# A change to a kernel

A Trainium2 kernel in raw Bass. Each change is traced through the code before it is run; then its result is given, and at the end why.

## The inputs

From the reference program:

~~~python
D_MODEL = 1024
BATCH = 1
SEQ = 256
DEPTH = 2
HEAD_DIM = 64
BLOCK = 128
LRU_WIDTH = D_MODEL // 2
LRU_BLOCKS = 8
LRU_BLOCK = LRU_WIDTH // LRU_BLOCKS
CONV_WIDTH = 4
LRU_C = 8.0
FOX_HEADS = (D_MODEL // 2) // HEAD_DIM
DIL_HEADS = (D_MODEL // 2) // HEAD_DIM
DIL_PATTERN = ((128, 1), (512, 4), (2048, 16))
SWA_Q_HEADS = (D_MODEL // 2) // HEAD_DIM
SWA_KV_HEADS = 2
SWA_WINDOW = 128
MEM_LEN = 256
XA_HEADS = 4
XA_HEAD_DIM = D_MODEL // XA_HEADS
D_FF = 4 * D_MODEL
ROPE_THETA = 10000.0
EPS = 1e-6
N_EVEN = (DEPTH + 1) // 2
N_ODD = DEPTH // 2
FOX_W = FOX_HEADS * HEAD_DIM
DIL_W = DIL_HEADS * HEAD_DIM
SWA_QW = SWA_Q_HEADS * HEAD_DIM
SWA_KW = SWA_KV_HEADS * HEAD_DIM
AB_IN = 2 * LRU_WIDTH + 3 * FOX_W + FOX_HEADS
AB_MIX = LRU_WIDTH + FOX_W
CD_IN = 3 * DIL_W + SWA_QW + 2 * SWA_KW
CD_MIX = DIL_W + SWA_QW
DEPTH_2 = 1
GRID_W = 64
N_Q_HEADS = 8
N_KV_HEADS = 2
ATTN_WIDTH = N_Q_HEADS * HEAD_DIM
KV_WIDTH = N_KV_HEADS * HEAD_DIM
Q_BLOCK = 128
DN_HEADS = 8
def setup_inputs(seed=0):
    out = dict(first_inputs(seed))
    for name, value in second_inputs(seed + 1).items():
        if name != "x":
            out[name + "_2"] = value
    return out
def setup_inputs(seed=0):
    import zlib
    import numpy as np
    out = dict(_drawn_inputs(seed))
    spreads = {}
    factors = {'lru_b_a': 8.0,
     'lru_b_i': 3.425,
     'cd_sink': 8.0,
     'xa_norm': 3.073,
     'b_ada_2': 5.005,
     'norm1_w_2': 3.358,
     'q_norm_w_2': 8.0,
     'k_norm_w_2': 8.0,
     'dn_norm_w_2': 7.719,
     'norm2_w_2': 3.332}
    for name, (base, spread) in spreads.items():
        noise = np.random.default_rng([zlib.crc32(name.encode()), seed]).standard_normal(out[name].shape)
        drawn = base * np.exp(spread * noise) if base else spread * noise
        out[name] = __import__('jax').numpy.asarray(drawn.astype(out[name].dtype))
    for name, factor in factors.items():
        out[name] = (out[name] * factor).astype(out[name].dtype)
    return out
~~~

## The kernel

This version passes the check below. Parts that the changes do not touch are left out, as marked.

~~~python
import math
from contextlib import ExitStack
import numpy as np
import concourse.bass as bass
from concourse import mybir
F32 = mybir.dt.float32
ALU = mybir.AluOpType
ACT = mybir.ActivationFunctionType
AX = mybir.AxisListType
P = 128
S = 256
D = 1024
DC = D // P
TT = S // P
# ... lines 15 to 38 left out
for _name, _n in (("ones", P), ("eps", 1), ("ident", P), ("rot2", P),
                  ("cum", 2 * P), ("cos2", S), ("sin2", S), ("neg", 2 * P), ("slot", CAP), ("ehd", DC * 16),
                  ("rot1", P), ("cos1", S), ("sin1", S), ("m_fox", 2 * S), ("m_dil", 2 * S), ("m_swa", 2 * S)):
# ... lines 42 to 44 left out
def constants():
# ... lines 46 to 63 left out
    put("rot1", rotation(64))
# ... lines 65 to 70 left out
    put("cos1", np.cos(ang))
    put("sin1", np.sin(ang))
# ... lines 73 to 93 left out
def dense_units(a):
# ... lines 95 to 98 left out
    def matrix(w, n=D, c0=0):
        for c in range(c0, c0 + n, 512):
            unit(w, 0, D, c, min(512, c0 + n - c))
    matrix(a["ab_w_in"], 2560)
    matrix(a["ab_w_out"])
    for layer in range(2):
        if layer:
# ... lines 106 to 113 stand in the diff
            if i in ADA_AFTER:
                ada_units[len(units)] = len(ada_units)
                unit(a["w_ada_2"], 0, D, 512 * (len(ada_units) - 1), 512)
        for c in range(0, D, 512):
            for r in range(0, FF, D):
                unit(a["mlp_w_down"][layer], r, D, c, 512)
    for c0 in (1280, 768, 0):
        unit(a["w_in_2"], 0, D, c0, 512)
    unit(a["w_kv_2"], 0, D, 0, 384)
    for c0 in (1792, 2304):
        unit(a["w_in_2"], 0, D, c0, 512)
    gates_at = len(units)
    unit(a["w_in_2"], 0, D, 2848, 512)
    unit(a["w_in_2"], 0, D, 3360, 512)
    for c0 in (3872, 4384):
        unit(a["w_in_2"], 0, D, c0, 512)
    unit(a["w_attn_up_2"], 0, 512, 0, D)
    unit(a["w_dn_up_2"], 0, 512, 0, D)
    matrix(a["w_o_2"])
    return units, ada_units, gates_at
def program(nc, a, out, plan):
    ctx = ExitStack()
    with ctx:
# ... lines 137 to 141 left out
        xTt, hTt, side = sb("xT", DC * S), sb("hT", DC * S), sb("side", 2080)
        cols, cons, small_w = sb("cols", NCOL), sb("cons", NCON), sb("small_w", 64 + 256 + 128)
        arena, lru_w_, rtp = sb("arena", 13104), sb("lru_w", 1024), sb("root_pairs", 1024)
        more, rt, rs, sml = sb("more", 1280), sb("root", S), sb("rstd", S), sb("sml", 760)
        pb = ctx.enter_context(nc.psum_tensor("pb", [P, 8, 512], F32))
        def view(t, at, *shape):
            v = t[:, at:at + math.prod(shape)]
            if len(shape) == 2:
                return v.rearrange("p (a b) -> p a b", a=shape[0])
            if len(shape) == 3:
                return v.rearrange("p (a b c) -> p a b c", a=shape[0], b=shape[1])
            return v
# ... lines 154 to 156 left out
        def con(name, *shape):
            return view(cons, CONS[name][0], *(shape or (CONS[name][1],)))
        ident, ones, eps = con("ident"), con("ones"), con("eps")
        cum, neg = con("cum", 2, P), con("neg", 2, P)
        ehd = con("ehd", DC, 16)
        LATE = CONS["rot1"][0]
        w_f, w_ba, w_rt = view(small_w, 0, DC, 8), view(small_w, 64, DC, 32), view(small_w, 320, DC, NE)
        xT, hT, memT = view(xTt, 0, DC, S), view(hTt, 0, DC, S), view(side, 0, DC, S)
        qT, kT, vt, yT = (view(arena, 2048 * i, *((2, 1024) if i == 2 else (DC, S))) for i in range(4))
        sm, pr, pT = view(arena, 8192, 2, 2, S), view(arena, 9216, 2, 2, S), view(arena, 10240, 2, 512)
        sq = view(arena, 8192, DC, S)
        mn = yT
        up, uc = view(side, 0, 4, 259), view(side, 1040, 4, S)
        gt = view(arena, 6144, 4, S)
        lru_w = view(lru_w_, 0, 8, P)
        l_r, l_i, l_a = view(side, 0, 4, S), view(arena, 8192, 4, S), view(arena, 9216, 4, S)
        l_g = view(lru_w_, 0, 4, S)
# ... lines 174 to 180 stand in the diff
        dz = view(arena, 6144, 4, S)
        tA, tB = view(arena, 7168, 4, S), view(arena, 8192, 4, S)
        cth, dzt = view(arena, 5120, 4, S), view(more, 0, 4, S)
        gq, gk, gv = view(side, 0, 4, S), view(arena, 3072, 2, S), view(arena, 3584, 2, P)
        ra2, rb2 = view(arena, 4096, 2, S), view(arena, 4608, 2, S)
        gaT, d_o = view(side, 1024, 4, S), view(side, 0, 4, S)
        ktok, vtok = view(arena, 9216, 2, 512), view(arena, 10240, 2, 512)
        sqk, gsq, gksq = view(arena, 7168, DC, S), view(lru_w_, 0, 4, S), view(rtp, 0, 2, S)
        s_A, s_L, s_R, s_tmp = arena[:, 7168:8192], arena[:, 8192:9216], arena[:, 11312:12336], arena[:, 3840:4096]
        s_RT = s_A
        Tc, T64 = view(arena, 12336, 16, NB), view(arena, 5120, 16, 2 * NB)
        Xc, X6c = view(rtp, 0, 16, NB), view(lru_w_, 0, 16, 2 * NB)
        d_qg, d_kg = view(cons, LATE, 8, P), view(cons, LATE + 1024, 8, P)
        d_kd, d_S = view(arena, 4096, 2, 8, HD), view(arena, 11312, 2, 8, HD)
        d_vf, d_vs, d_v2 = view(more, 0, 2, 8, HD), view(arena, 7168, 2, 8, HD), view(arena, 8192, 2, 8, HD)
        osq = view(arena, 8192, 4, S)
        dnT = view(arena, 3072, 4, S)
        h2t, xe = view(arena, 0, 2, 1024), view(arena, 2048, DC, 512)
        rw = [arena[0:NE, 6144 + S * i:6144 + S * (i + 1)] for i in range(4)]
        Ph, Pq = view(arena, 10240, 2, 512), view(side, 1024, 2, 2 * P)
        tg, hg = view(arena, 7168, 2, S), view(arena, 7680, 2, S)
        hgT, yq, PGq = view(arena, 8192, 2, 2, P), view(arena, 8704, 2, S), view(arena, 9216, 2, S)
        sat = [0]
        def small(*shape):
            v = view(sml, sat[0], *shape)
# ... lines 206 to 224 left out
        d_LT, d_AT, d_TT = (view(ring, i * UNIT, 2, 16, P) for i in (LSLOT, ASLOT, TSLOT))
# ... lines 226 to 235 left out
        for e in range(NE):
            for j in range(NU):
                units.append((a["w_experts"][NU * e + j], D, 512))
                slot_of.append(ESLOT[j])
        nth = [slot_of[:u + 1].count(slot_of[u]) for u in range(len(units))]
        sga, sgd = view(ring, GSLOT * UNIT, DC, S), view(ring, GSLOT * UNIT + DC * S, DC, S)
# ... lines 242 to 252 left out
        rot_ready = sem("rotated")
# ... lines 254 to 270 left out
        one_ready, tt_zero, t64_zero, solved = sem("identity"), sem("diagonals_zeroed"), sem("wide_zeroed"), sem("solved")
# ... lines 272 to 278 left out
        STAGES = [("fox", 8), ("xa0", 4), ("dil", 8), ("swa", 8), ("xa1", 4), ("gqa", 8)]
        HEADS = dict(STAGES)
        FIRST_HEAD = {}
        for _s, _h in STAGES:
# ... lines 283 to 288 stand in the diff
            return 8 * (h % 2) + 2 * (h // 2)
        def rows_of(g, n=NB):
            return slice(n * g, n * g + n)
        def copied(eng, *names):
            for name in names:
                b, _, use = fillings[name]
                eng.wait_ge(freed[b], use)
        def outs(stage):
            step = 1 if stage in WIDE else 2
            return [f"o{FIRST_HEAD[stage] + h}" for h in range(0, HEADS[stage], step)]
# ... lines 299 to 303 left out
        def _(pe):
            at, bank, norms, hs = [0], [0], [0], [0]
            def fill(name, b=None):
                if b is None:
# ... lines 308 to 314 left out
            def mark(ins, name, complete=True, u=None):
                b, _, use = fillings[name]
                marks[b] += 1
                ins.then_inc(filled[b], 1)
                if complete:
                    fillings[name] = (b, marks[b], use)
                if u is not None:
                    unit_read[u] = (b, marks[b])
            def take():
                while at[0] in ada_units:
                    at[0] += 1
                u = at[0]
                at[0] += 1
                pe.wait_ge(loaded[slot_of[u]], 16 * nth[u])
                return slot_ap(u), u
            def mm(o, l, r, st, sp):
                return nc.tensor.matmul(o, l, r, start=st, stop=sp)
# ... lines 332 to 335 left out
            def columns(tag, rhs, kc=DC, ready=None):
                w, u = take()
                nt = w.shape[2] // P
                for b in range(0, nt, 2):
                    ps = fill(f"{tag}{b // 2}")
                    for j in range(2):
                        for k in range(kc):
                            if ready is not None and b == 0 and j == 0:
                                ready(k)
                            last = mm(ps[:, j * S:(j + 1) * S], w[:, k, (b + j) * P:(b + j + 1) * P],
                                      rhs[:, k, :], k == 0, k == kc - 1)
                    mark(last, f"{tag}{b // 2}", u=u if b + 2 >= nt else None)
            def rows(tag, lhs, w, u, c0, n):
                for t in range(TT):
                    ps = fill(f"{tag}{t}")
                    for k in range(DC):
                        last = mm(ps[:, 0:n], lhs[:, k, t * P:(t + 1) * P], w[:, k, c0:c0 + n], k == 0, k == DC - 1)
                    mark(last, f"{tag}{t}", u=u if t == TT - 1 else None)
            def twice(tag, w):
                for g in range(2):
                    ps = fill(f"{tag}{g}")
                    for k in range(DC):
                        last = mm(ps[:, 0:S], w[:, k, g * P:(g + 1) * P], hT[:, k, :], k == 0, k == DC - 1)
                    mark(last, f"{tag}{g}")
            def norm(tag, sq=sq):
                ps = fill(f"norm_{tag}")
                for c in range(DC):
                    pe.wait_ge(norm_sq, 8 * norms[0] + c + 1)
                    last = mm(ps[:, 0:S], ones, sq[:, c, :], c == 0, c == DC - 1)
# ... lines 365 to 367 left out
            def gates(n, part, parts, b=None):
                if part == 0:
                    if n % 2 == 0:
                        gate_unit[0] = take()
                    gate_unit[1] = fill(f"sg{n // 2}_{n % 2}", b)
                (w, u), ps = gate_unit
                for m in range(2 * DC * part // parts, 2 * DC * (part + 1) // parts):
                    j, k = divmod(m, DC)
                    c = 2 * (n % 2) + j
                    last = mm(ps[:, j * S:(j + 1) * S], w[:, k, c * P:(c + 1) * P], hT[:, k, :], k == 0, k == DC - 1)
                if part == parts - 1:
                    mark(last, f"sg{n // 2}_{n % 2}", u=u if n % 2 else None)
            proj = {}
            def open_projection(tag):
                proj["w"] = [take(), take()]
                proj["tag"] = tag
                proj["banks"] = [fill(f"{tag}{b // 2}_{b % 2}", b) for b in range(4)]
            def project(k, half_=None, first=False, final=False):
                for c in range(DC) if half_ is None else range(4 * half_, 4 * half_ + 4):
                    w, u = proj["w"][c // 4]
                    last = nc.tensor.matmul(proj["banks"][c // 2][:, (c % 2) * S:(c % 2 + 1) * S],
                                            w[:, k, (c % 4) * P:(c % 4 + 1) * P], yT[:, k, :],
# ... lines 390 to 392 left out
            def between_fox(h, part):
                if h < 4:
                    if part == 0:
                        pe.wait_ge(lru_out, h + 1)
                    project(h, part, first=h == 0)
                elif h < 6:
                    copied(pe, f"o{2 * (h - 4)}")
                    project(h, part)
                elif h + part == 7:
                    copied(pe, "o4")
                    project(6, h - 6)
            def between_cd(base, h, part):
                g = base + h
                if g >= 2 and (g + part) % 2 == 1:
                    c = (g - 2) // 2
                    copied(pe, f"o{FIRST_HEAD['dil'] + 2 * c}")
                    project(c, 1 - part, first=c == 0)
            def between_cross(stage, h, part):
                if h and (h > 1 or part):
# ... lines 412 to 418 stand in the diff
                    if wide:
                        return [(qT[:, 2 * h + j, :], kT[:, 2 * h + j, :]) for j in range(2)]
                    if stage in ("fox", "dil"):
                        return [(qT[r, h // 2, :], kT[r, h // 2, :])]
                    if stage == "swa":
                        return [(qT[r, 4 + h // 2, :], kT[r, 4 + h // 4, :])]
                    return [(gq[r, h // 2, :], gk[r, h // 4, :])]
                def values(h, kb):
                    if wide:
                        return [vt[:, kb, 256 * h + P * j:256 * h + P * (j + 1)] for j in range(2)]
                    if stage in ("fox", "dil"):
                        return [vt[:, kb, HD * h:HD * h + HD]]
                    if stage == "swa":
                        return [vt[:, kb, 512 + HD * (h // 4):512 + HD * (h // 4) + HD]]
                    return [gv[:, kb, HD * (h // 4):HD * (h // 4) + HD]]
                def scores(h):
                    n = h0 + h
                    ps = fill(f"s{n}", 4 + n % 2)
                    for qb in range(2):
# ... lines 438 to 440 left out
                        for j, (q, k) in enumerate(ops):
                            last = mm(o, q[:, qb * P:(qb + 1) * P], k[:, 0:nk], j == 0,
                                      j == len(ops) - 1 and stage != "fox")
                        if stage == "fox":
                            last = mm(o, ident[0:8, h:h + 1].broadcast_to([8, P]), cc[:, 0:nk], False, True)
# ... lines 446 to 458 left out
                def weigh(h):
# ... lines 460 to 464 left out
                    for j in range(2 if wide else 1):
                        o = ps[:, j * S:(j + 1) * S] if wide else ps[half(h), 0:S]
                        mm(o, values(h, 0)[j], pT[:, n % 2, 0:S], True, False)
                        lo = P if causal else 0
                        last = mm(o[:, lo:S], values(h, 1)[j], pT[:, n % 2, S:2 * S - lo], False, True)
                    if wide or h % 2:
                        mark(last, f"o{n if wide else n - 1}")
# ... lines 472 to 477 stand in the diff
                    if between is not None:
                        between(h, 0)
# ... lines 480 to 482 left out
                    if stage == "gqa" and h < 6:
                        gates(3 + h // 2, 2 * (h % 2) + 1, 4)
                    if between is not None:
                        between(h, 1)
# ... lines 487 to 489 left out
            def gate_up(e):
                ps = fill(f"gu{e}", e % 2)
                for m in range(4):
                    w, u = take()
                    w = w.rearrange("p (k q n) -> p k q n", k=2, q=4)
                    for k in range(2):
                        for q in range(4):
                            last = mm(ps[quad(q), :], xe[:, 2 * m + k, e * CAP:(e + 1) * CAP], w[:, k, q, :],
                                      m == 0 and k == 0, m == 3 and k == 1)
                    mark(last, f"gu{e}", m == 3, u)
            def turn_gates(e):
                pe.wait_ge(PG_ready, e + 1)
                ps = fill(f"pg{e}", 2)
                for t in range(TT):
# ... lines 504 to 511 left out
            def down(e):
                copied(pe, f"ht{e}")
                ps = fill(f"dn{e}", 3)
                for m in range(2):
                    w, u = take()
                    w = w.rearrange("p (f q n) -> p f q n", f=4, q=4)
                    for i in range(4):
                        f = 4 * m + i
                        for q in range(4):
                            last = mm(ps[quad(q), 0:S], hgT[:, e % 2, f % 2, (f // 2) * CAP:(f // 2 + 1) * CAP], w[:, i, q, :],
# ... lines 522 to 534 left out
            ready = chunk_wait(h_ready)
            ps = fill("ab_f")
            for k in range(DC):
                ready(k)
                last = mm(ps[0:8, 0:S], w_f[:, k, :], hT[:, k, :], k == 0, k == DC - 1)
            mark(last, "ab_f")
            columns("ab_u", hT)
            columns("ab_gate", hT)
            pe.wait_ge(lru_w_in, 16)
            pe.wait_ge(late_in, 16)
            for c in range(4):
                pe.wait_ge(uc_ready, c + 1)
                ps = fill(f"lr{c}")
                for j in range(2):
                    last = mm(ps[:, j * S:(j + 1) * S], lru_w[:, 4 * j + c, :], uc[:, c, :], True, True)
# ... lines 550 to 562 stand in the diff
                if layer == 0:
                    norm("mem")
                pe.wait_ge(mn_ready, 8 * (layer + 1))
# ... lines 566 to 582 stand in the diff
                project(7, final=True)
            def modulation(i):
                pe.wait_ge(ada_ready, i + 1)
                ps = fill(f"ada{i}", 4)
                for f in range(4):
                    last = mm(ps[:, f:f + 1], ada_acc[:, i % 4, f * P:(f + 1) * P], ones[:, 0:1], True, True)
                mark(last, f"ada{i}")
            def mlp(layer):
                norm(f"mlp{layer}")
                ready = chunk_wait(h_ready)
                for i in range(8):
                    columns(f"up{layer}_{i}_", hT, ready=ready if i == 0 else None)
                    if i in ADA_TURN:
                        modulation(6 * layer + ADA_TURN.index(i))
                for side_ in range(2):
                    names = [f"dn{layer}_{side_}_{f}" for f in range(4)]
                    banks = [fill(nm, f) for f, nm in enumerate(names)]
                    for g in range(4):
                        w, u = take()
                        for f in range(4):
                            for k in range(DC):
                                if side_ == 0 and f == 0 and k % 2 == 0:
                                    pe.wait_ge(hid_ready, 16 * layer + 4 * g + k // 2 + 1)
                                last = mm(banks[f][:, 0:S], w[:, k, f * P:(f + 1) * P],
# ... lines 607 to 614 left out
            ready = chunk_wait(h_ready)
            def turned(*rs):
                for r in rs:
# ... lines 618 to 644 stand in the diff
            cross(1)
            mlp(1)
            norm("final")
            norm("n1")
            ready = chunk_wait(h_ready)
            ps = fill("ba")
            for t in range(TT):
                for k in range(DC):
                    if t == 0:
                        ready(k)
                    last = mm(ps[:, 32 * t:32 * t + 32], hT[:, k, t * P:(t + 1) * P], w_ba[:, k, :], k == 0, k == DC - 1)
            mark(last, "ba")
            columns("dk", hT)
            columns("dq", hT)
            columns("aq", hT)
            pe.wait_ge(g_ready, 1)
            ps = fill("gc")
            for t in range(TT):
                for d in range(2):
                    mm(ps[:, 16 * t + 8 * d:16 * t + 8 * d + 8], cum[:, d, :], gl[:, t, 8 * d:8 * d + 8], True, True)
                last = mm(ps[:, 32 + 16 * t:48 + 16 * t], ones, gl[:, t, :], True, True)
            mark(last, "gc")
            def head_sums(tag, chunks, b=None):
                ps = fill(f"{tag}_sum", b)
                for i, (c, sq_, count) in enumerate(chunks):
                    pe.wait_ge(l2_sq, count)
                    last = mm(ps[0:16, 0:S], ehd[:, c, :], sq_, i == 0, i == len(chunks) - 1)
                mark(last, f"{tag}_sum")
            def head_spread(tag, order, inverse, count, b=None):
                pe.wait_ge(inv_ready, count)
                for r in order:
                    ps = fill(f"{tag}{r}", None if b is None else b + r)
                    for j in range(2):
                        c = 2 * (2 * r + j)
                        for i in range(2):
                            last = mm(ps[half(i), j * S:(j + 1) * S], ident[0:16, c + i:c + i + 1].broadcast_to([16, HD]),
# ... lines 681 to 684 left out
            w, u = take()
            twice("ak", w)
            head_spread("l2", (2, 3, 0, 1), rs[0:16, :], 1)
            rows("av", hT, w, u, 2 * P, P)
            def triangle(h):
                r, c = half(h), h // 2
                ps = fill(f"kk{h}", 4 + 2 * (h % 2))
                for t in range(TT):
                    tok = slice(t * P, (t + 1) * P)
                    mm(ps[:, t * P:(t + 1) * P], cv[r, 4 + c, tok], cv[r, 4 + c, tok], True, True)
                    last = mm(ps[:, (2 + t) * P:(3 + t) * P], cv[r, 4 + c, tok], cv[r, c, tok], True, True)
                mark(last, f"kk{h}")
                ps = fill(f"gr{h}", 5 + 2 * (h % 2))
                for d in range(2):
                    for t in range(TT):
                        j = 2 * d + t
                        last = mm(ps[:, j * P:(j + 1) * P],
# ... lines 702 to 704 left out
            for i, tag in enumerate(("dv", "dz")):
                w, u = take()
                for c in range(4):
# ... lines 708 to 711 left out
                    for k in range(DC):
                        last = mm(ps[:, j * S:(j + 1) * S], w[:, k, c * P:(c + 1) * P], hT[:, k, :], k == 0, k == DC - 1)
# ... lines 714 to 719 left out
            for r in range(3):
                copied(pe, f"qn{r}")
                ps = fill(f"rotg{r}")
                mark(mm(ps, con("rot2"), PAIRS[r], True, True), f"rotg{r}")
            gates(2, 0, 1)
            def gqa_ready():
                pe.wait_ge(rot_ready, 10)
                copied(pe, "av0", "av1")
            attention("gqa", gqa_ready)
            pe.wait_ge(cvs_ready, 3)
            for i in range(2):
                for t in range(TT):
# ... lines 732 to 856 left out
            columns("wo0_", sga, ready=lambda k: pe.wait_ge(mg_ready, k // 2 + 1))
            columns("wo1_", sga)
            norm("n2")
            ready = chunk_wait(h_ready)
# ... lines 861 to 867 left out
            for t in range(TT):
                for i in range(2):
                    ps = fill(f"h2_{t}{i}")
                    for c in range(4):
                        last = nc.tensor.transpose(ps[:, c * P:(c + 1) * P], hT[:, 4 * i + c, t * P:(t + 1) * P], ident)
# ... lines 873 to 875 left out
            for t in range(TT):
# ... lines 877 to 880 left out
            for t in range(TT):
# ... lines 882 to 885 left out
            for c in range(DC):
                ps = fill(f"xe{c}")
                for t in range(TT):
                    last = mm(ps, h2t[:, t, c * P:(c + 1) * P], Ph[:, t, :], t == 0, t == 1)
# ... lines 890 to 903 left out
        def pairs(ps):
# ... lines 905 to 908 left out
        def _(sp):
# ... lines 910 to 934 left out
            for u in range(len(units)):
                w, nr, ncol = units[u]
                at = slot_of[u] * UNIT
                if u == 2:
                    sp.dma_start(lru_w_[:, :], a["lru_w"]).then_inc(lru_w_in, 16)
# ... lines 940 to 949 left out
                elif before is not None:
# ... lines 951 to 961 left out
                             xT[:, 2 * c:2 * c + 2, :]).then_inc(out_sent, 16)
            sp.wait_ge(out_sent, 64)
        @block.gpsimd
# ... lines 965 to 970 stand in the diff
            b, m = unit_read[GATES_AT - 4]
            pool.wait_ge(filled[b], m)
# ... lines 973 to 1000 left out
        def _(act):
# ... lines 1002 to 1008 left out
            def copy(name, dst, src=lambda ps: ps, scale=1.0):
                ps, free = full(act, name)
                fn(dst, src(ps), ACT.Copy, scale=scale).then_inc(free, 1)
            def squares(src, names=None, signal=None, base=0, dst=sq):
                for c in range(DC):
                    if names is not None:
                        copied(act, names[c])
                    if signal is not None:
                        act.wait_ge(signal, base + c + 1)
                    fn(dst[:, c, :], src[:, c, :], ACT.Square).then_inc(norm_sq, 1)
            def root(tag):
                ps, free = full(act, f"norm_{tag}")
                fn(rt[:, :], ps[:, 0:S], ACT.Sqrt, scale=1.0 / D, bias=eps).then_inc(free, 1)
            def residual(tag):
                return [f"{tag}{c // 4}_{c % 4 // 2}" for c in range(DC)]
            pcount = [0]
            def gates(n):
# ... lines 1026 to 1032 stand in the diff
                    e = n % 2
                    act.wait_ge(mx_ready, n + 1)
                    ps, free = full(act, f"s{n}")
                    for qb in range(2):
                        nk = P if causal and qb == 0 else S
                        src = sm[:, e, qb, 0:nk] if causal else pairs(ps)[:, qb, :]
                        ins = fn(pr[:, e, qb, 0:nk], src, ACT.Exp, bias=nmx[:, e, qb:qb + 1],
                                 accum_out=den[:, e, qb:qb + 1])
                        if not causal and qb:
                            ins.then_inc(free, 1)
                    if stage == "swa":
                        ins = fn(es[:, e, :], nmx[:, e, :], ACT.Exp, bias=col("sink", h))
                    if causal:
                        ins.then_inc(p_ready, 1)
                def turned(h):
                    n = h0 + h
                    ps, _ = full(act, f"t{n}")
                    w = 384 if causal else 512
                    b = fillings[f"t{n}"][0]
                    fn(pT[:, n % 2, 0:w], ps[:, 0:w], ACT.Copy).then_inc(freed[b], 1)
                exps(0)
# ... lines 1054 to 1059 stand in the diff
                    elif h % 2:
                        copy(f"o{h0 + h - 1}", out_of(h // 2), lambda ps: ps[:, 0:S])
                    if stage == "gqa" and h in (1, 3, 5):
                        gates(3 + h // 2)
# ... lines 1064 to 1074 left out
            for i in range(2):
                copy(f"ab_u{i}", up[:, 2 * i:2 * i + 2, 3:3 + S], pairs)
            act.wait_ge(sp_abs, 2)
            fn(fz[1], fz[0], ACT.Exp, scale=-1.0).then_inc(sp_exp, 1)
            for i in range(2):
                copy(f"ab_gate{i}", gt[:, 2 * i:2 * i + 2, :], pairs)
# ... lines 1081 to 1085 left out
            copy("ab_q0", qT[:, 0:2, :], pairs, 0.125)
# ... lines 1087 to 1090 left out
            fn(l_r, l_r, ACT.Tanh).then_inc(la_ready, 1)
            copy("ab_q1", qT[:, 2:4, :], pairs, 0.125)
            act.wait_ge(lw_ready, 1)
# ... lines 1094 to 1102 stand in the diff
                    squares(memT)
                    root("mem")
                squares(xT, names)
                for j in range(2):
                    copy(f"xk{layer}_0_{j}", kT[:, 2 * j:2 * j + 2, :], pairs)
# ... lines 1108 to 1119 stand in the diff
                for n in range(16):
                    copied(act, f"up{layer}_{n // 2}_{n % 2}")
                    fn(hid[:, 2 * n:2 * n + 2, :], pairs(hrelu[:, n % 2, :]), ACT.Square).then_inc(hid_ready, 1)
            cross(0, residual("abo"))
# ... lines 1124 to 1126 left out
            for i in range(2):
                copy(f"cd_qc{i}", zr[:, 2 * i:2 * i + 2, :], pairs, 0.125)
            for i in range(2):
# ... lines 1130 to 1142 stand in the diff
            squares(xT, [f"dn1_{c // 4}_{c % 4}" for c in range(DC)])
            root("final")
            squares(xT, signal=fin_ready)
# ... lines 1146 to 1157 left out
            for i in range(2):
                copy(f"dk{i}", cp[:, 4 + 2 * i:6 + 2 * i, 2:2 + S], pairs)
# ... lines 1160 to 1163 left out
            copy("dq0", cp[:, 0:2, 2:2 + S], pairs)
# ... lines 1165 to 1167 left out
            copy("dq1", cp[:, 2:4, 2:2 + S], pairs)
            copy("aq0", gq[:, 0:2, :], pairs)
# ... lines 1170 to 1173 left out
            copy("aq1", gq[:, 2:4, :], pairs)
# ... lines 1175 to 1184 left out
            for t in range(TT):
                copy(f"av{t}", gv[:, t, :], lambda ps: ps[:, 0:P])
            for h in range(8):
# ... lines 1188 to 1195 left out
                if h in (1, 3):
                    copy(f"dv{h // 2}", cp[:, 7 + h:9 + h, 2:2 + S], pairs)
                if h in (5, 7):
                    i = h // 2 - 2
                    ps, _ = full(act, f"dz{i}")
                    fn(dzt[:, 2 * i:2 * i + 2, :], pairs(ps), ACT.Tanh, scale=0.5).then_inc(dzt_ready, 1)
# ... lines 1202 to 1206 left out
            attention("gqa", lambda c: gaT[:, c, :])
            for t in range(TT):
                copy(f"tok0{t}", ktok[:, t, :])
            for t in range(TT):
# ... lines 1211 to 1229 left out
            for b in range(2):
                for e in range(2):
                    copy(f"do{e}{b}", d_o[half(e), 2 * b:2 * b + 2, :], lambda ps: pairs(ps[half(e), :]))
# ... lines 1233 to 1240 left out
            for t in range(TT):
# ... lines 1242 to 1244 left out
            for t in range(TT):
# ... lines 1246 to 1256 left out
        def _(dve):
# ... lines 1258 to 1263 left out
            def invert(tag):
                copied(dve, f"norm_{tag}")
                link(V.reciprocal(rs[:, :], rt[:, :]))
            def norm(tag, gain, dst=None, signal=None):
                invert(tag)
                for c in range(DC):
                    V.scalar_tensor_tensor((hT if dst is None else dst)[:, c, :], xT[:, c, :], gain(c), rs[:, :],
                                           ALU.mult, ALU.mult).then_inc(h_ready if signal is None else signal, 1)
            def shifted_norm(tag, gain, shift):
                invert(tag)
                for c in range(DC):
                    link(V.scalar_tensor_tensor(hT[:, c, :], xT[:, c, :], gain[:, c:c + 1], rs[:, :], ALU.mult, ALU.mult))
                    V.tensor_scalar(hT[:, c, :], hT[:, c, :], modc[:, shift + c:shift + c + 1], None, ALU.add).then_inc(h_ready, 1)
            def add(tag):
                for i in range(4):
                    ps, free = full(dve, f"{tag}{i // 2}_{i % 2}")
                    V.tensor_tensor(xT[:, 2 * i:2 * i + 2, :], xT[:, 2 * i:2 * i + 2, :], pairs(ps), ALU.add).then_inc(free, 1)
            def log1p(t, e_count, res, z):
# ... lines 1282 to 1286 left out
                link(V.tensor_scalar(t[2], t[1], 1.0 / 17, None, ALU.mult))
                for k in (15, 13, 11, 9, 7, 5, 3):
                    link(V.scalar_tensor_tensor(t[2], t[2], 1.0 / k, t[1], ALU.add, ALU.mult))
# ... lines 1290 to 1296 stand in the diff
                    e = n % 2
                    ps, free = full(dve, f"s{n}")
                    if mask is None:
                        V.tensor_reduce(nmx[:, e, :], pairs(ps), AX.X, ALU.max, negate=True).then_inc(mx_ready, 1)
                        return
                    for qb in range(2):
                        nk = P if qb == 0 else S
                        start = col("sink", h) if stage == "swa" else NEG
                        ins = V.tensor_tensor_reduce(
                            out=sm[:, e, qb, 0:nk], in0=ps[:, qb * S:qb * S + nk], in1=con(mask, 2, S)[:, qb, 0:nk],
                            scale=1.0, scalar=start, op0=ALU.add, op1=ALU.max, accum_out=mxr[:, e, qb:qb + 1])
                    ins.then_inc(free, 1)
                    copied(dve, f"s{n}")
                    V.tensor_scalar(nmx[:, e, :], mxr[:, e, :], -1.0, None, ALU.mult).then_inc(mx_ready, 1)
                def scale(h):
                    n = h0 + h
                    e = n % 2
                    if mask is None:
                        copied(dve, f"s{n}")
                    else:
                        masked[0] += 1
                        dve.wait_ge(p_ready, masked[0])
                    if stage == "swa":
                        link(V.tensor_tensor(den[:, e, :], den[:, e, :], es[:, e, :], ALU.add))
                    link(V.reciprocal(den[:, e, :], den[:, e, :]))
                    for qb in range(2):
                        nk = P if mask and qb == 0 else S
                        ins = V.tensor_scalar(pr[:, e, qb, 0:nk], pr[:, e, qb, 0:nk], den[:, e, qb:qb + 1], None, ALU.mult)
                    ins.then_inc(pn_ready, 1)
                row_max(0)
# ... lines 1327 to 1332 stand in the diff
            masked = [0]
            dve.wait_ge(small_in, 48)
            link(V.tensor_scalar(sp_t[3], col("lam", 0, 4), -1.0, None, ALU.mult))
# ... lines 1336 to 1380 left out
            for c in range(4):
                ins = V.tensor_tensor_scan(l_i[:, c, :], l_a[:, c, :], uc[:, c, :], 0.0, ALU.mult, ALU.add)
                link(ins)
                V.scalar_tensor_tensor(yT[:, c, :], l_i[:, c, :], 0.5, gt[:, c, :], ALU.mult, ALU.mult).then_inc(lru_out, 1)
            attention("fox")
            add("abo")
            def cross(layer):
                if layer == 0:
                    invert("mem")
                    link(V.tensor_tensor(memT, memT, rs[:, :].unsqueeze(1).broadcast_to([P, DC, S]), ALU.mult))
                for c in range(DC):
                    V.tensor_scalar(mn[:, c, :], memT[:, c, :], col(f"mem_norm{layer}", c), None, ALU.mult).then_inc(mn_ready, 1)
                norm(f"xa{layer}", lambda c: col(f"xa_norm{layer}", c))
                attention(f"xa{layer}")
                add(f"xo{layer}_")
# ... lines 1396 to 1429 left out
            def rotate(name, z, dst, cs, sn, ta, tb):
                ps, free = full(dve, name)
                both = lambda t: con(t).unsqueeze(1).broadcast_to([P, 2, S])
                V.tensor_tensor(ta, z, both(cs), ALU.mult)
                V.tensor_tensor(tb, pairs(ps), both(sn), ALU.mult).then_inc(free, 1)
                copied(dve, name)
                V.tensor_tensor(dst, ta, tb, ALU.add).then_inc(rot_ready, 1)
            cross(0)
# ... lines 1438 to 1448 stand in the diff
            mlp(1)
            norm("final", lambda c: col("final_norm", c), xT, fin_ready)
            dve.wait_ge(fin_ready, 8)
# ... lines 1452 to 1474 left out
            for t in range(TT):
# ... lines 1476 to 1487 left out
            for t in range(TT):
# ... lines 1489 to 1499 left out
            head_inverse("l2", rs[0:16, :], rt[0:16, :])
            for r in (2, 3, 0, 1):
                ps, free = full(dve, f"l2{r}")
                z = cv[:, 2 * r:2 * r + 2, :]
                V.scalar_tensor_tensor(z, z, 0.0625 if r < 2 else 0.5, pairs(ps), ALU.mult, ALU.mult).then_inc(free, 1)
# ... lines 1505 to 1530 left out
            for i in range(2):
                ps, free = full(dve, f"dz{i}")
                dve.wait_ge(dzt_ready, i + 1)
                V.scalar_tensor_tensor(dz[:, 2 * i:2 * i + 2, :], dzt[:, 2 * i:2 * i + 2, :], 1.0, pairs(ps),
                                       ALU.add, ALU.mult).then_inc(free, 1)
            head_inverse("qn", QINV, QROOT)
            for r in range(3):
                ps, free = full(dve, f"qn{r}")
                z = PAIRS[r]
                V.scalar_tensor_tensor(z, z, wq8 if r < 2 else col("k_norm"), pairs(ps), ALU.mult, ALU.mult).then_inc(free, 1)
            silu(2)
            for r in range(3):
                dve.wait_ge(rot_ready, 7 + r)
# ... lines 1544 to 1603 left out
            for r in range(2):
                ps, free = full(dve, f"on{r}")
                o = d_o[:, 2 * r:2 * r + 2, :]
                V.scalar_tensor_tensor(o, o, col("dn_norm"), pairs(ps), ALU.mult, ALU.mult).then_inc(free, 1)
# ... lines 1608 to 1610 left out
            for tag, dst in (("au", sga), ("du", sgd)):
                for b in range(4):
# ... lines 1613 to 1616 left out
                    V.scalar_tensor_tensor(z, z, 1.0, pairs(ps), ALU.add, ALU.mult).then_inc(free, 1)
# ... lines 1618 to 1657 left out
            def gated(e):
                V.tensor_tensor(Pq[:, e % 2, :].rearrange("p (t q r) -> p t q r", t=TT, q=4),
                                Ph[:, :, e * CAP:(e + 1) * CAP].unsqueeze(2).broadcast_to([P, TT, 4, CAP]),
                                aff[:, :, e:e + 1].unsqueeze(3).broadcast_to([P, TT, 4, CAP]), ALU.mult).then_inc(PG_ready, 1)
# ... lines 1662 to 1684 left out
def kernel(**inputs):
# ... lines 1686 to 1736 left out
    for u, (w, r0, nr, c0, ncol) in enumerate(units):
        part = w[r0:r0 + nr, c0:c0 + ncol].reshape(nr // P, P, ncol).transpose(1, 0, 2)
# ... lines 1739 to 1747 left out
~~~

## The check

Each version is built for the chip and then run in the instruction-level simulator with its race detector on. The run must end, and the outputs must be finite and agree with the reference within bounds. A version can fail by a data race, a semaphore race, a deadlock, NaN or inf, wrong values, a read of memory that it has not written, or a refusal by the build. The simulator fills memory that was never written with NaN and refuses most reads of bytes that still belong to an earlier tile. The race detector takes semaphore waits and drains, with what follows from them, as order. Queue order serves between TensorE's matmuls and transposes, except in the row-tile case below; on another engine it does not order a compute instruction's write after an earlier compute instruction's read, whatever the distance. It also counts as data races, when nothing orders them, two engines on one PSUM bank and 32-partition quadrant, reads included; two matmuls from different row tiles of one tiling mode into one bank and quadrant; and two Pool instructions in which different Q7 cores both read or both write the same 16 partitions, the cores being counted from each operand's start partition. A wait on an engine's compute instruction covers its earlier compute instructions. Most reads of SBUF or PSUM bytes last written under another tensor's name are refused, padding included.

## Change 1, to the kernel above

~~~diff
--- before.py
+++ after.py
@@ -106,8 +106,9 @@
             matrix(a["cd_w_in"], 2048)
             unit(a["cd_w_kv"], 0, D, 0, 384)
             matrix(a["cd_w_out"])
-        matrix(a["xa_w_kv"][layer], 2 * D)
+        matrix(a["xa_w_kv"][layer])
         matrix(a["xa_w_q"][layer])
+        matrix(a["xa_w_kv"][layer], D, D)
         matrix(a["xa_w_o"][layer])
         for i in range(8):
             unit(a["mlp_w_up"][layer], 0, D, 512 * i, 512)
@@ -174,7 +175,7 @@
         fz = [arena[0:8, 1024 + S * i:1024 + S * (i + 1)] for i in range(4)]
         fy = [arena[0:8, 3072 + S * i:3072 + S * (i + 1)] for i in range(4)]
         cc = fy[3]
-        zr, ra, rb = view(arena, 6144, 14, S), view(arena, 9728, 2, S), view(arena, 10240, 2, S)
+        zr, zd, ra, rb = view(arena, 6144, 8, S), view(arena, 11264, 6, S), view(lru_w_, 0, 2, S), view(lru_w_, 512, 2, S)
         hid, hrelu = view(arena, 0, FC, S), view(arena, 10240, 2, 512)
         ada_acc = view(arena, 8192, 4, 512)
         cv, cp = view(arena, 0, 12, S), view(arena, 8192, 12, 260)
@@ -283,6 +284,8 @@
             FIRST_HEAD[_s] = sum(HEADS[s] for s in FIRST_HEAD)
         CAUSAL = {"fox": "m_fox", "dil": "m_dil", "swa": "m_swa"}
         WIDE = ("xa0", "xa1")
+        def unrotated(r):
+            return zr[:, 2 * r:2 * r + 2, :] if r < 4 else zd[:, 2 * r - 8:2 * r - 6, :]
         PAIRS = [gq[:, 0:2, :], gq[:, 2:4, :], gk]
         QROOT, QINV = rtp[0:16, 512:768], rtp[0:16, 768:1024]
         def at_n(h):
@@ -412,7 +415,7 @@
                     k = 2 * (h - 1) - 1 + part
                     copied(pe, f"o{FIRST_HEAD[stage] + k // 2}")
                     project(k, first=k == 0)
-            def attention(stage, ready, between=None):
+            def attention(stage, ready, between=None, late=None):
                 h0, heads, causal, wide = FIRST_HEAD[stage], HEADS[stage], stage in CAUSAL, stage in WIDE
                 def operands(h):
                     r = half(h)
@@ -472,6 +475,8 @@
                 ready()
                 scores(0)
                 scores(1)
+                if late is not None:
+                    late()
                 for h in range(heads):
                     if stage == "gqa" and h < 6:
                         gates(3 + h // 2, 2 * (h % 2), 4)
@@ -550,13 +555,15 @@
                 mark(last, f"lr{c}")
             columns("ab_q", hT)
             columns("ab_k", hT)
-            w, u = take()
-            rows("ab_v", hT, w, u, 0, 512)
             def fox_ready():
-                copied(pe, *(f"ab_{t}{i}" for t in "qkv" for i in range(2)))
+                copied(pe, *(f"ab_{t}{i}" for t in "qk" for i in range(2)))
                 pe.wait_ge(f_ready, 1)
-            open_projection("abo")
-            attention("fox", fox_ready, between_fox)
+            def fox_late():
+                w, u = take()
+                rows("ab_v", hT, w, u, 0, 512)
+                open_projection("abo")
+                copied(pe, "ab_v0", "ab_v1")
+            attention("fox", fox_ready, between_fox, fox_late)
             copied(pe, "o6")
             project(7, final=True)
             def cross(layer):
@@ -566,17 +573,19 @@
                 columns(f"xk{layer}_0_", mn)
                 norm(f"xa{layer}")
                 columns(f"xk{layer}_1_", mn)
-                for i in range(2):
-                    w, u = take()
-                    rows(f"xv{layer}_{i}_", mn, w, u, 0, 512)
                 ready = chunk_wait(h_ready)
                 columns(f"xq{layer}_0_", hT, ready=ready)
                 columns(f"xq{layer}_1_", hT)
-                open_projection(f"xo{layer}_")
                 stage = f"xa{layer}"
+                def late():
+                    for i in range(2):
+                        w, u = take()
+                        rows(f"xv{layer}_{i}_", mn, w, u, 0, 512)
+                    open_projection(f"xo{layer}_")
+                    copied(pe, *(f"xv{layer}_{i}_{j}" for i in range(2) for j in range(2)))
                 attention(stage, lambda: copied(
-                    pe, *(f"x{t}{layer}_{i}_{j}" for t in "qkv" for i in range(2) for j in range(2))),
-                    lambda h, part: between_cross(stage, h, part))
+                    pe, *(f"x{t}{layer}_{i}_{j}" for t in "qk" for i in range(2) for j in range(2))),
+                    lambda h, part: between_cross(stage, h, part), late)
                 project(5)
                 copied(pe, *outs(stage))
                 project(6)
@@ -618,27 +627,28 @@
                     copied(pe, *(("cd_qc0", "cd_qc1", "cd_kc0", "cd_kc1", "cd_qd0", "cd_qd1")[r:r + 1]
                                  or ("cd_kd0", "cd_kd1")))
                     ps = fill(f"rot{r}")
-                    mark(mm(ps, con("rot1"), zr[:, 2 * r:2 * r + 2, :], True, True), f"rot{r}")
+                    mark(mm(ps, con("rot1"), unrotated(r), True, True), f"rot{r}")
             columns("cd_qc", hT, ready=ready)
             columns("cd_kc", hT)
             turned(0, 1)
             w, u = take()
             rows("cd_vc", hT, w, u, 0, 512)
             turned(2, 3)
-            columns("cd_qd", hT)
-            w, u = take()
-            twice("cd_kd", w)
-            turned(4, 5)
-            rows("cd_vd", hT, w, u, 2 * P, P)
-            turned(6)
             def dil_ready():
                 copied(pe, "cd_vc0", "cd_vc1")
                 pe.wait_ge(rot_ready, 4)
+            def dil_late():
+                columns("cd_qd", hT)
+                w, u = take()
+                twice("cd_kd", w)
+                turned(4, 5)
+                rows("cd_vd", hT, w, u, 2 * P, P)
+                turned(6)
+                open_projection("cdo")
             def swa_ready():
                 copied(pe, "cd_vd0", "cd_vd1")
                 pe.wait_ge(rot_ready, 7)
-            open_projection("cdo")
-            attention("dil", dil_ready, lambda h, part: between_cd(0, h, part))
+            attention("dil", dil_ready, lambda h, part: between_cd(0, h, part), dil_late)
             attention("swa", swa_ready, lambda h, part: between_cd(8, h, part))
             copied(pe, *outs("swa"))
             project(7, final=True)
@@ -965,6 +975,7 @@
         def _(pool):
             pool.wait_ge(lru_out, 4)
             pool.dma_start(memT, a["memT"].rearrange("(c p) t -> p c t", p=P)).then_inc(mem_in, 16)
+            pool.wait_ge(rot_ready, 7)
             nc.gpsimd.memset(s_R, 0.0).then_inc(one_ready, 1)
             pool.wait_ge(one_ready, 1)
             nc.gpsimd.memset(s_R[:, 0:NB * NB:NB + 1], 1.0).then_inc(one_ready, 1)
@@ -1026,7 +1037,7 @@
                 ps, free = full(act, f"sg{n // 2}_{n % 2}")
                 dst = (sga, sgd)[n // 4]
                 fn(dst[:, 2 * (n % 4):2 * (n % 4) + 2, :], pairs(ps), ACT.Tanh, scale=0.5).then_inc(free, 1)
-            def attention(stage, out_of):
+            def attention(stage, out_of, late=None):
                 h0, heads, causal, wide = FIRST_HEAD[stage], HEADS[stage], stage in CAUSAL, stage in WIDE
                 def exps(h):
                     n = h0 + h
@@ -1054,6 +1065,8 @@
                 for h in range(heads):
                     if h + 1 < heads:
                         exps(h + 1)
+                    if h == 0 and late is not None:
+                        late()
                     turned(h)
                     if wide:
                         copy(f"o{h0 + h}", yT[:, 2 * h:2 * h + 2, :], pairs)
@@ -1094,9 +1107,10 @@
             fn(l_r, l_r, ACT.Sqrt, scale=0.5).then_inc(lx_ready, 1)
             for i in range(2):
                 copy(f"ab_k{i}", kT[:, 2 * i:2 * i + 2, :], pairs)
-            for t in range(TT):
-                copy(f"ab_v{t}", vt[:, t, 0:512])
-            attention("fox", lambda c: yT[:, 4 + c, :])
+            def fox_late():
+                for t in range(TT):
+                    copy(f"ab_v{t}", vt[:, t, 0:512])
+            attention("fox", lambda c: yT[:, 4 + c, :], fox_late)
             def cross(layer, names):
                 if layer == 0:
                     act.wait_ge(mem_in, 16)
@@ -1108,12 +1122,13 @@
                 root(f"xa{layer}")
                 for j in range(2):
                     copy(f"xk{layer}_1_{j}", kT[:, 4 + 2 * j:6 + 2 * j, :], pairs)
-                for i in range(2):
-                    for t in range(TT):
-                        copy(f"xv{layer}_{i}_{t}", vt[:, t, 512 * i:512 * (i + 1)])
                 for i in range(4):
                     copy(f"xq{layer}_{i // 2}_{i % 2}", qT[:, 2 * i:2 * i + 2, :], pairs, 1.0 / 16)
-                attention(f"xa{layer}", None)
+                def late():
+                    for i in range(2):
+                        for t in range(TT):
+                            copy(f"xv{layer}_{i}_{t}", vt[:, t, 512 * i:512 * (i + 1)])
+                attention(f"xa{layer}", None, late)
             def mlp(layer):
                 squares(xT, residual(f"xo{layer}_"))
                 root(f"mlp{layer}")
@@ -1130,13 +1145,14 @@
                 copy(f"cd_kc{i}", zr[:, 4 + 2 * i:6 + 2 * i, :], pairs)
             for t in range(TT):
                 copy(f"cd_vc{t}", vt[:, t, 0:512])
-            for i in range(2):
-                copy(f"cd_qd{i}", zr[:, 8 + 2 * i:10 + 2 * i, :], pairs, 0.125)
-            for g in range(2):
-                copy(f"cd_kd{g}", zr[:, 12 + g, :], lambda ps: ps[:, 0:S])
-            for t in range(TT):
-                copy(f"cd_vd{t}", vt[:, t, 512:640], lambda ps: ps[:, 0:P])
-            attention("dil", lambda c: yT[:, c, :])
+            def dil_late():
+                for i in range(2):
+                    copy(f"cd_qd{i}", zd[:, 2 * i:2 * i + 2, :], pairs, 0.125)
+                for g in range(2):
+                    copy(f"cd_kd{g}", zd[:, 4 + g, :], lambda ps: ps[:, 0:S])
+                for t in range(TT):
+                    copy(f"cd_vd{t}", vt[:, t, 512:640], lambda ps: ps[:, 0:P])
+            attention("dil", lambda c: yT[:, c, :], dil_late)
             attention("swa", lambda c: yT[:, 4 + c, :])
             cross(1, residual("cdo"))
             mlp(1)
@@ -1290,7 +1306,7 @@
                 link(V.scalar_tensor_tensor(t[2], t[2], 1.0, t[0], ALU.add, ALU.mult))
                 link(V.tensor_scalar(t[0], z, 0.0, None, ALU.max))
                 link(V.scalar_tensor_tensor(res, t[2], 2.0, t[0], ALU.mult, ALU.add))
-            def attention(stage, between=None):
+            def attention(stage, between=None, late=None):
                 h0, heads, mask = FIRST_HEAD[stage], HEADS[stage], CAUSAL.get(stage)
                 def row_max(h):
                     n = h0 + h
@@ -1327,6 +1343,8 @@
                 for h in range(heads):
                     if h + 1 < heads:
                         row_max(h + 1)
+                    if h == 0 and late is not None:
+                        late()
                     scale(h)
                     if between is not None:
                         between(h)
@@ -1438,11 +1456,13 @@
             mlp(0)
             norm("cd", lambda c: col("cd_norm", c))
             dsts = [qT[:, 0:2, :], qT[:, 2:4, :], kT[:, 0:2, :], kT[:, 2:4, :], qT[:, 4:6, :], qT[:, 6:8, :], kT[:, 4:6, :]]
-            for r in range(7):
-                if r:
-                    dve.wait_ge(rot_ready, r)
-                rotate(f"rot{r}", zr[:, 2 * r:2 * r + 2, :], dsts[r], "cos1", "sin1", ra, rb)
-            attention("dil")
+            def rotations(*rs):
+                for r in rs:
+                    if r:
+                        dve.wait_ge(rot_ready, r)
+                    rotate(f"rot{r}", unrotated(r), dsts[r], "cos1", "sin1", ra, rb)
+            rotations(0, 1, 2, 3)
+            attention("dil", late=lambda: rotations(4, 5, 6))
             attention("swa")
             add("cdo")
             cross(1)
~~~

### Trace

1. Hunks in diff order.
- `dense_units`: `xa_w_kv` splits into its first 1024 columns, then `xa_w_q`, then `matrix(..., D, D)`, then `xa_w_o`.
- Views: `zr` becomes arena 6144..8192, `zd` is arena 11264..12800, and `ra`, `rb` are `lru_w_` 0..512 and 512..1024.
- `unrotated(r)` selects `zr` or `zd`.
- PE `attention` gains `late`, run after `scores(0)`, `scores(1)`.
- Fox, cross and dil on PE: V (for dil also swa's q, k, v and rot4..6) and `open_projection` move into `late`.
- Pool: `wait_ge(rot_ready, 7)` before the `s_R` memset.
- ACT: V copies move to `late`, after `exps(1)`; `zd` is written there.
- DVE: rotations 4..6 move to `late`, after `row_max(1)`.

2. Weight order. Cross on PE takes xk0, xk1, xq0, xq1, xv0, xv1, then two for xo. The units are kv at columns 0 and 512, q twice, kv at `range(1024, 2048, 512)` with `min(512, 2048 - c)` = 512, then o. These match. Fox still takes u, gate, q, k, v, out; dil takes qc, kc, vc, qd, kd, then two for cdo. The `w, u` of `twice` and `rows("cd_vd")` is one unit in one closure. The unit count is unchanged, so `ada_units` and `gates_at` keep their numbers.

3. Can a late fill deadlock on banks 4 and 5, held by s(n) and s(n+1)? The choice of bank for `b=None` is left out, so all eight are assumed possible. In fox and dil `s{n}` is freed by the last `tensor_tensor_reduce` in `row_max`; DVE runs `row_max(0)` and `row_max(1)` before `late` or `scale(0)`. In xa the free comes from ACT's `exps` at qb = 1; ACT runs `exps(0)` and `exps(1)` before `late()`, and they need only `mx_ready` from DVE. No engine needs PE past `scores(1)` for this, so both banks come free.

4. Next, the late work itself. Fox: PE fills ab_v0 and ab_v1, ACT copies both before `turned(0)`, then PE passes `open_projection` and `copied`. Xa: four fills in order xv_0_0, 0_1, 1_0, 1_1, and ACT's nested loops use that order. Dil: PE fills cd_qd0, cd_qd1, cd_kd0, cd_kd1, then rot4, rot5, cd_vd0, cd_vd1, rot6. ACT copies qd0, qd1, kd0, kd1, vd0, vd1. PE's waits are qd0 for r = 4, qd1 for r = 5 and the kd pair for r = 6. DVE does rot4..6 ahead of `scale(0)`; it needs only PE and ACT steps that do not wait for `pn_ready`. PE's head 0 transpose comes after `late`. No cycle.

5. Does an open accumulation in banks 0..3 meet a `None` fill? `open_projection` is the last filling act of every `late`, so the round-robin fills precede it. The first `project` calls are at h = 0 in fox, h = 1 in xa and g = 2 in dil, all after `late`. Swa has no late and keeps cdo's banks. Each reuse of a bank waits for its free, so ACT or DVE readers are separated from PE writes.

6. Is `yT` (arena 6144..8192) overwritten under a late reader? `mn` is `yT`, and xv now reads it after the scores. ACT writes `yT[:, 2h:2h+2]` only after `full` on `o{n}`, whose matmul follows xv on PE. The Trainium skill's tensor-engine page says matmuls start and complete in program order, so the `o` mark covers the xv reads. In dil, `zr` now coincides exactly with `yT`; its readers are rot0..3 on PE and DVE. `dil_ready` waits `rot_ready` 4 before any score, so ACT's first dil output is later than all of them.

7. `hT` is read late by ab_v, cd_qd, cd_kd and cd_vd. Its next DVE write is the norm in the following `cross`, after `add("abo")` or `add("cdo")`, which waits for final projection fills issued later on PE. Closed by that `full`.

8. Overlaps in dil while heads 0 and 1 are in flight: `sm` 8192..9216, `pr` 9216..10240, `pT` 10240..11264. `zd` starts at 11264, so it touches none of them. The destinations are `qT[:, 4:8]` and `kT[:, 4:6]`, while dil reads chunks 0..3 of both. `vt[:, t, 512:640]` is disjoint from dil's columns 0:512. `swa_ready` still waits cd_vd and `rot_ready` 7.

9. Rotation scratch. `pr` is live during rotations 4..6, and the scratch is out of the arena. Earlier users of `lru_w_` are the LRU weights and `l_g`; both end before `lru_out` 4, then fox, xa0 and mlp(0) pass through PE and ACT waits before rot0. Between rotations, `dve.wait_ge(rot_ready, r)` with r = 4, 5, 6 orders the previous `ADD` before the next write of `ra`. Inside one, `copied(dve, name)` waits on the `tb` instruction and covers the `ta` write. The counts run 1..4, then 5..7. Later users `gsq` and `X6c` belong to the second block, beyond swa and xa1.

10. Does `zd` collide with `s_R` (11312..12336)? The memset once came just after `lru_out` 4, and `zd` would destroy it. Pool now waits for `rot_ready` 7. That seventh `ADD` follows DVE's reads of `zd`, and each of those followed `full` on its rot fill, hence PE's read and ACT's write. The memset and diagonal of ones therefore come last. Pool owes nobody anything in between on the printed lines: the memT DMA is issued before the wait, and the next printed wait on another engine is on a second-block unit.

11. `Tc` begins at 12336 and shares bytes with `zd` up to 12800. With `T64` at 5120..6144 fitting NB = 32, `Tc` ends at 12848. The lines that write it are left out; if they are on Pool they follow the new wait. `T64` shares its bytes with `vt`, which argues that block zeroing happens late; nothing printed shows an early write to `Tc`. `cp` ends at 11312 and meets 48 columns of `zd`, but it is written by second-block copies.

12. Legality and bounds. `zd` pairs for r = 4, 5, 6 are chunks 0:2, 2:4 and 4:6 of 6, and 11264 + 1536 = 12800 lies under 13104. The rot matmul takes a 512-column moving operand, one bank. Each DVE rotate instruction has at most one PSUM input. Pool's new instruction is a wait only. `vt` at 4096..6144 is clear of `cc` at 3840..4096 for the late ab_v copy.

13. Semaphores shared by bank: could the delayed `copied(dve, "s{n}")` in `scale` for xa be met by another increment? Bank 4's next fill waits for the s0 free first, so a larger value arises only after the awaited one. `rot_ready` has DVE as its sole printed source, and increments 8 to 10 come in the second block.

14. Weighing. The riskiest new access is ACT's write of `zd` over `s_R`'s bytes, closed by `pool.wait_ge(rot_ready, 7)`; next is xv's late read of `mn`, closed by PE order ahead of `o{n}`. The remaining doubt is in the omitted bank choice and the writes to `Tc`. The forecast is that the version passes.

Verdict before the run: it passes the check (chance of passing: 85 in 100).

### Result

The version passed the check. It also gave the right result on a Trainium2 chip.

## Why change 1 passed

A near version failed with a data race:

~~~text
RaceCondition: Single-core race (core 0)
WRITE(arena) without proper synchronization with prior op WRITE(arena) which is Pool instruction #6, but this WRITE is only synchronized with Pool instructions through #4.
Prior Instruction I-6208 :  PL Memset out=[dt.float32@arena_set+11312:[[13104, 128], [1, 1024]]] mode=Const constant=0  update:S[identity]++1
Current Instruction I-6572 : ACT Activation wait:S[bank_filled2]>=19 out=[dt.float32@arena_set+11264:[[13104, 128], [1, 512]]] in=[dt.float32@pb_set+1024:[[4096, 128], [1, 512]], 0, 0.125, 0] func=ActivationFunctionType.Copy  update:S[bank_freed2]++1
~~~

From that version to this one:

~~~diff
--- before.py
+++ after.py
@@ -976,4 +976,5 @@
             pool.wait_ge(lru_out, 4)
             pool.dma_start(memT, a["memT"].rearrange("(c p) t -> p c t", p=P)).then_inc(mem_in, 16)
+            pool.wait_ge(rot_ready, 7)
             nc.gpsimd.memset(s_R, 0.0).then_inc(one_ready, 1)
             pool.wait_ge(one_ready, 1)
~~~

The easiest place to break was the new home of `zd`. `view(arena, 11264, 6, S)` spans 11264 to 12800, and `s_R` is `arena[:, 11312:12336]`, wholly inside it. Pool zeroes `s_R` and puts ones on its diagonal. Before the change its only printed guard was `pool.wait_ge(lru_out, 4)`, harmless while the rotation inputs and scratch ended at 10752.

The near version has the new `zd` but not `pool.wait_ge(rot_ready, 7)`. Its message names the pair: the Pool Memset of 1024 columns at 11312, and an ACT Copy of 512 columns at 11264 with scale 0.125, which matches `copy(f"cd_qd{i}", ...)` at i = 0. They share 11312 to 11776, 464 columns. The memset is Pool instruction #6, and the ACT write is ordered only behind Pool #4.

The added wait puts the memset last. The seventh `rot_ready` comes from the final `ADD` in `rotations(4, 5, 6)`, which follows DVE's reads of `zd`, PE's `rot` matmuls and ACT's writes. Without it, the diagonal could also be overwritten by projections (not run).

The rule comes from the message and the check: two engines writing the same bytes need an order made by waits. The code supplies it through `rot_ready`.

The trace in hindsight. The forecast was right. Step 10 decided it: it found `zd` over `s_R` and closed the overlap with `pool.wait_ge(rot_ready, 7)`, the line missing from the near version.

One line of step 1 is false: for dil, V does not move into `late`. `rows("cd_vc", ...)` and the `cd_vc` copies stay ahead of the attention, and only swa's q, k, v, rot4..6 and `open_projection` move. Step 4 lists the moved work correctly, so the forecast does not depend on that line. 

Steps 3 and 5 rested on the left-out bank choice in `fill`, and step 11 on the left-out lines that write `Tc`. The pass settles both doubts for the simulator, and the separate chip run gave the right result.

To carry over. When a view is moved onto arena bytes that another engine initialises early for a later phase, compare both ranges and check that the initialising write waits for the last reader of the moved view.
